# A change to a kernel

A Trainium2 kernel in raw Bass. Each change is traced through the code before it is run; then its result is given, and at the end why.

## The inputs

From the reference program:

~~~python
D_MODEL = 1024
BATCH = 1
SEQ = 256
DEPTH = 4
CHUNK = 64
N_MIXERS = 3
EPS = 1e-6
N_FOX = (DEPTH + 2) // 3
N_S5 = (DEPTH + 1) // 3
N_POOL = DEPTH // 3
FOX_HEADS = 16
FOX_HEAD_DIM = D_MODEL // FOX_HEADS
Q_BLOCK = 128
FOX_IN = 3 * D_MODEL + FOX_HEADS
FORGET_BIAS_CENTER = 3.0
S5_GROUP = 16
S5_GROUPS = D_MODEL // S5_GROUP
S5_STATE = 64
S5_DT_MIN = 1e-3
S5_DT_MAX = 1e-1
POOL_WINDOWS = (2, 4, 8, 16)
POOL_GROUPS = len(POOL_WINDOWS)
POOL_WIDTH = D_MODEL // POOL_GROUPS
D_FF = -(-8 * D_MODEL // (3 * 256)) * 256
F32 = jnp.float32
DEPTH_2 = 2
ROPE_BASE = 10000.0
LN_EPS = 1e-5
NEG = -1e30
RET_HEADS = 4
RET_DIM = 64
RET_W = RET_HEADS * RET_DIM
MLA_HEADS = 8
MLA_NOPE = 64
MLA_ROPE = 32
MLA_V = 64
MLA_Q_RANK = 256
MLA_KV_RANK = 128
MLA_W = MLA_HEADS * MLA_V
MLSTM_HEADS = 4
MLSTM_DIM = 64
MLSTM_W = MLSTM_HEADS * MLSTM_DIM
MLSTM_CONV = 4
MIX_W = RET_W + MLA_W + MLSTM_W
D_IN = sum(IN_SIZES)
D_FF_2 = 2816
N_EXPERTS = 8
TOP_K = 2
D_FF_EXPERT = 3584
def setup_inputs(seed=0):
    out = dict(first_inputs(seed))
    for name, value in second_inputs(seed + 1).items():
        if name != "x":
            out[name + "_2"] = value
    return out
def setup_inputs(seed=0):
    import zlib
    import numpy as np
    out = dict(_drawn_inputs(seed))
    spreads = {}
    factors = {'s5_a_re': 62.792,
     'pool_b': 7.781,
     'ret_gn_w_2': 28.514,
     'mla_q_norm_w_2': 8.0,
     'mla_kv_norm_w_2': 8.0,
     'mlstm_conv_b_2': 8.0,
     'mlstm_b_i_2': 8.0,
     'mlstm_gn_w_2': 8.0,
     'ln1_w_2': 3.332,
     'ln1_b_2': 3.355,
     'ln2_w_2': 3.801,
     'ln2_b_2': 3.406}
    for name, (base, spread) in spreads.items():
        noise = np.random.default_rng([zlib.crc32(name.encode()), seed]).standard_normal(out[name].shape)
        drawn = base * np.exp(spread * noise) if base else spread * noise
        out[name] = jnp.asarray(drawn.astype(out[name].dtype))
    for name, factor in factors.items():
        out[name] = (out[name] * factor).astype(out[name].dtype)
    return out
~~~

## The kernel

This version passes the check below. Parts that the changes do not touch are left out, as marked.

~~~python
from contextlib import ExitStack
import numpy as np
import concourse.bass as bass
from concourse import mybir
P = 128
S = 256
TT = S // P
D = 1024
KD = D // P
DEPTH1 = 4
N_HEADS = 16
HD = 64
# ... lines 13 to 15 left out
G5, C5, P5 = 64, 16, 64
GPT = P // C5
# ... lines 18 to 31 left out
NCK, CK = 32, 8
# ... lines 33 to 44 left out
def constant_table():
# ... lines 46 to 61 left out
    def rope(half):
        inv = 10000.0 ** (-np.arange(half, dtype=np.float32) / np.float32(half))
# ... lines 64 to 87 left out
    half = np.where(np.arange(P) < 64, -1.0, 1.0)[:, None]
    early["half_sign"] = half
    early["turn_scale"] = -half * TWO_PI
    early["row_group"] = (np.arange(P)[:, None] // C5 == np.arange(GPT)[None, :]) * 1.0
    early["experts"] = np.tile(np.arange(N_EXP), (P, 1))
    early["chunk_tokens"] = np.tile(np.arange(NCK) * float(CK), (P, 1))
    early["own_channel"] = (np.arange(P)[:, None] % C5 == np.arange(C5)[None, :]) * 1.0
    pick = np.zeros((P, C5 + GPT * 2 * C5))
    for j in range(GPT):
        for c in range(C5):
            pick[j * C5 + c, C5 + 2 * C5 * j + c] = 1.0
# ... lines 99 to 132 left out
        reg, adds, before, rounds = self.loops.pop()
# ... lines 134 to 145 left out
def build(nc, inp, table, out):
# ... lines 147 to 149 left out
    with ctx:
        def sb(name, shape, dt=F32):
            return ctx.enter_context(nc.sbuf_tensor(name, shape, dt))
        def sem(name):
            return ctx.enter_context(nc.semaphore(name))
# ... lines 155 to 158 left out
        const = sb("const", [P, n_early])
# ... lines 160 to 166 left out
        ps = ctx.enter_context(nc.psum_tensor("ps", [P, 8, 512], F32))
        def cst(name, p=P, lo=0, n=None):
            a, width = const_at[name]
            if a >= n_early:
                a += LATE_AT - n_early
                return arena[0:p, a + lo:a + (width if n is None else lo + n)]
            return const[0:p, a + lo:a + (width if n is None else lo + n)]
        ident = cst("ident")
# ... lines 175 to 206 left out
        wT = cv(8, GPT, P)
        v_g = cv(8, GPT, CK, C5)
        k_all = cv(8, CK, C5)
        uT = cv(8, S)
        b_zip = cv(C5 + G5 * 2 * C5)
        cv.at = 25616
        s5p = cv(12, G5)
        a_re, a_im, dt5, mag, phi_hi, phi_lo, k_re, k_im, t0, t1, t2, t3 = (s5p[:, i, :] for i in range(12))
        mag8 = t0
        bb = b_zip[:, C5:].rearrange("p (g c) -> p g c", c=2 * C5)[:, :, 0:C5]
        bb_turn = k_all.rearrange("p a b c -> p (a b) c")
        c_T = uT.rearrange("p a b -> p (a b)").rearrange("p (a k n) -> p a k n", a=2, k=8)
        b_own = arena[:, 14592:15616].rearrange("p (g c) -> p g c", c=C5)
        b_other = arena[:, 15616:16640].rearrange("p (g c) -> p g c", c=C5)
        c_in = arena[:, 16640:18688].rearrange("p (a k n) -> p a k n", a=2, k=8)
        lam_in = arena[:, 18688:18944].rearrange("p (a n) -> p a n", a=2)
        p_re, p_im = (arena[:, i * 576:(i + 1) * 576].rearrange("p (k g) -> p k g", g=G5) for i in range(2))
        p_tmp = arena[:, 1152:1664].rearrange("p (a n) -> p a n", a=2)
        d_own = arena[:, 1664:1792].rearrange("p (k c) -> p k c", c=C5)
        turn_n = arena[:, 0:2048].rearrange("p (g n) -> p g n", n=NCK)
        whole_n = arena[:, 2048:4096].rearrange("p (g n) -> p g n", n=NCK)
        mag_n = whole_n
        part_a = arena[:, 0:1024].rearrange("p (a n) -> p a n", a=2)
        part_b = arena[:, 1024:2048].rearrange("p (a n) -> p a n", a=2)
        cos_n, sin_n, z_n = (ring[:, i, 4096:6144].rearrange("p (k n) -> p k n", k=4) for i in range(3))
        u_ck = xT.rearrange("p a b -> p (a b)").rearrange("p (j t n) -> p j t n", j=GPT, t=8)
        y_rows = xT.rearrange("p a b -> p (a b)").rearrange("p (i t j c) -> p i t j c", i=2, t=CK, j=GPT)
# ... lines 234 to 241 stand in the diff
        row_tmp = cv(2, D)
        rowv = arena[:, 15360:17408].rearrange("p (a n) -> p a n", a=2)
        r_qk = arena[:, 0:1024].rearrange("p (a n) -> p a n", a=4)
        r_v = arena[:, 1024:1536].rearrange("p (a n) -> p a n", a=2)
        r_g = arena[:, 1536:2048].rearrange("p (a n) -> p a n", a=2)
        m_qk = arena[:, 5120:6144].rearrange("p (a n) -> p a n", a=4)
        m_v = arena[:, 6144:6664].rearrange("p (a h n) -> p a h n", a=2, h=4)
        m_o = arena[:, 6664:7176].rearrange("p (a n) -> p a n", a=2)
        gates = arena[:, 7176:9224].rearrange("p (a n) -> p a n", a=8)
        q_mla = arena[:, 5120:7168].rearrange("p (a n) -> p a n", a=8)
        k_mla = arena[:, 7168:9216].rearrange("p (a n) -> p a n", a=8)
        v_mla = arena[:, 9224:10248].rearrange("p (a n) -> p a n", a=2)
        cT = arena[:, 10248:11016].rearrange("p (a n) -> p a n", a=3)
        hn = arena[:, 13312:14336].rearrange("p (a n) -> p a n", a=16)
        tmp_a = arena[:, 14336:15360]
        last_slot = arena[:, LATE_AT:LATE_AT + SLOT]
        def tmp_sq(i, n):
            return tmp_a[:, i * S:i * S + n]
        c_rows = arena[:, 0:768].rearrange("p (a n) -> p a n", a=2)
        kr_T = arena[:, 768:1024]
        vec_ml = small[:, 64:240]
        cv = Carve()
        acc = cv(TT, D)
        cv(2, NSUB * S), cv(2, NSUB * S)
        perm = cv(N_EXP, TT, CAP)
        perm_w = cv(N_EXP, TT, CAP)
        gate_T = cv(N_EXP, S)
# ... lines 269 to 279 left out
        def expert_slot(n):
            return ring[:, n, :] if n < RING else last_slot
        loaded = [sem(f"slot_loaded{i}") for i in range(RING)]
        released = [sem(f"slot_released{i}") for i in range(RING)]
        const_loaded = sem("const_loaded")
        x_loaded = sem("x_loaded")
        bias_loaded = sem("bias_loaded")
        vec_loaded = sem("vec_loaded")
        x_ready = sem("x_ready")
        full_act = sem("psum_full_for_act")
        full_dve = sem("psum_full_for_dve")
        drained_act = sem("act_drained_psum")
        drained_dve = sem("dve_drained_psum")
        act_to_dve = sem("act_result_for_dve")
        dve_to_act = sem("dve_result_for_act")
        dve_to_pe = sem("dve_result_for_pe")
        act_step = sem("act_step_done")
        dve_step = sem("dve_step_done")
        gate_full = sem("gate_full")
        up_full = sem("up_full")
        silu_ready = sem("silu_ready")
        hid_ready = sem("hidden_ready")
        act_to_pe = sem("act_result_for_pe")
        s5_loaded = sem("s5_parameters_loaded")
        c_ready = sem("s5_output_rows_ready")
        turned_ready = sem("s5_input_maps_ready")
        turned_full = sem("s5_input_maps_turned")
# ... lines 307 to 312 stand in the diff
        S5_LOADS = 16 * 11
        ex_loaded = [sem(f"expert_gate_up_loaded{i}") for i in range(RING + 1)]
        ex_down_loaded = [sem(f"expert_down_loaded{i}") for i in range(RING + 1)]
        ex_released = [sem(f"expert_gate_up_released{i}") for i in range(RING + 1)]
        ex_down_released = [sem(f"expert_down_released{i}") for i in range(RING + 1)]
        rows_loaded = sem("row_vectors_loaded")
        rows_used = sem("row_vectors_used")
        overflow_ready = sem("overflow_flag_ready")
        router_loaded = sem("router_loaded")
        late_step = sem("dve_late_step_done")
        late_to_act = sem("last_variance_for_act")
        late_to_dve = sem("last_deviation_for_dve")
        out_stored = sem("out_stored")
        MAGIC = 1.5 * 2.0 ** 23
        PI = 3.1415925
        TWO_PI_HI, TWO_PI_LO = 6.28125, 2 * np.pi - 6.28125
        block = ctx.enter_context(nc.Block())
        gu1 = inp["ffn_w_gate_up"]
        FFNS = {("a", i): (gu1[i, :, 0:D_FF], gu1[i, :, D_FF:2 * D_FF], inp["ffn_w_down"][i]) for i in range(DEPTH1)}
        FFNS["b"] = (inp["ffn_w_gate_2"][0], inp["ffn_w_up_2"][0], inp["ffn_w_down_2"][0])
        N_CH = D_FF // FC
        @block.sync
        def _(sp):
            t = Tally()
            use = [0]
            sp.dma_start(x[:, :, :], inp["x"][0].rearrange("(t p) d -> p t d", p=P)).then_inc(x_loaded, 16)
            sp.dma_start(const[:, :], table[:, 0:n_early]).then_inc(const_loaded, 16)
# ... lines 340 to 446 left out
        def _(act):
# ... lines 448 to 460 left out
            def then(ins):
                ins.then_inc(act_step, 1)
                act.wait_ge(act_step, t.up("act_step"))
            def drain(ins):
                ins.then_inc(drained_act, 1)
                return t.up("drained_act")
# ... lines 467 to 475 left out
            def xT_banks(g, for_dve=False):
                for j in (0, 2):
                    full()
                    for kk in range(2):
                        k = 2 * j + kk
                        ins = act.activation(xT[:, k, :], ps[:, j, kk * S:(kk + 1) * S], ACT.Copy,
# ... lines 482 to 495 left out
            def s5_maps(c):
# ... lines 497 to 503 left out
                if c >= 3:
                    T = c - 3
                    act.wait_ge(turned_full, T + 1)
                    b = 2 * ((c - 1) % 2)
                    act.activation(wT[:, T, :, :].rearrange("p (b j) n -> p b (j n)", b=2), ps[:, b:b + 2, :], ACT.Copy)\
                       .then_inc(turned_kept, 1)
            def fox(j):
# ... lines 511 to 515 left out
                then(act.activation(f_buf[0:16, 1, :], f_buf[0:16, 1, :], ACT.Exp, scale=-1.0))
                act.activation(f_buf[0:16, 1, :], f_buf[0:16, 1, :], ACT.Ln, bias=one[0:16]).then_inc(act_to_dve, 1)
                for i in range(4):
                    full()
                    drain(act.activation(qT[:, 2 * i:2 * i + 2, :],
                                         ps[:, (5 + i) % 8, :].rearrange("p (a b) -> p a b", b=S), ACT.Copy,
                                         scale=HD ** -0.5))
                attend(8)
            def attend(pairs):
                for i in range(pairs + 1):
                    if i < pairs:
                        act.wait_ge(dve_to_act, t.up("dve_to_act"))
                        for r in range(2):
                            for q, (a, b) in enumerate(((0, P), (P, 3 * P))):
                                c = 16 + 8 * (i % 2) + 2 * q + r
                                ins = act.activation(prob[:, i % 2, r, a:b], prob[:, i % 2, r, a:b], ACT.Exp,
                                                     bias=small[:, c:c + 1], accum_out=small[:, c + 4:c + 5])
                        ins.then_inc(act_to_dve, 1)
                    if i >= 1:
                        full()
                        drain(act.activation(probT[:, (i - 1) % 2, :, :], ps[:, 4:6, 0:3 * P], ACT.Copy))
            def s5():
                rms_xT(3, VEC_AT["mix_norm_g"] + KD)
                act.wait_ge(dve_to_act, t.up("dve_to_act"))
                turns = turn_n.rearrange("p (k g) n -> p k (g n)", k=4)
                act.activation(sin_n, turns, ACT.Sin, scale=cst("turn_scale"))
                then(act.activation(cos_n, turns, ACT.Sin, scale=TWO_PI / 2))
                then(act.activation(cos_n, cos_n, ACT.Square))
# ... lines 544 to 558 stand in the diff
                    act.activation(part_b[0:64, p % 2, :], z_n[64:P, p, :], ACT.Copy)
                    act.activation(part_b[64:P, p % 2, :], z_n[0:64, p, :], ACT.Copy).then_inc(act_to_dve, 1)
                def short_part(p):
                    full()
                    drain(act.activation(uT[:, 2 * p:2 * p + 2, :].rearrange("p a n -> p (a n)"), ps[:, p, :], ACT.Copy))
                swap(0)
                swap(1)
                other_half(0)
                swap(2)
                other_half(1)
                swap(3)
                other_half(2)
                short_part(0)
                other_half(3)
                for p in (1, 2, 3):
                    short_part(p)
                for i in range(2):
                    full()
                    drain(act.activation(y_rows[:, i, :, 0:4, :].rearrange("p t j c -> p j t c"),
                                         ps[:, 4 + 2 * i, :].rearrange("p (j t c) -> p j t c", j=4, t=CK), ACT.Copy))
                act.wait_ge(dve_to_act, t.up("dve_to_act"))
                act.activation(gT[:, 0:4, :], gT[:, 0:4, :], ACT.Gelu_apprx_tanh)
                act.wait_ge(dve_to_act, t.up("dve_to_act"))
                act.activation(gT[:, 4:8, :], gT[:, 4:8, :], ACT.Gelu_apprx_tanh).then_inc(act_to_pe, 1)
                for c in range(2):
                    for i in range(TT):
                        full()
# ... lines 586 to 609 left out
            def hybrid(l):
                xT_banks(None)
                full()
                drain(act.activation(r_qk, ps[:, 4:6, :].rearrange("p b (a n) -> p (b a) n", a=2), ACT.Copy))
                for i in range(TT):
                    full()
                    act.activation(r_v[:, i, :], ps[:, 6 + i, 0:S], ACT.Copy)
                    drain(act.activation(r_g[:, i, :], ps[:, 6 + i, S:2 * S], ACT.Silu))
                for i in range(TT):
                    full()
                    act.activation(m_v[:, i, :, 0:HD], ps[:, 4 + i, 0:S].rearrange("p (h n) -> p h n", n=HD), ACT.Copy)
# ... lines 621 to 635 left out
                for i in range(TT):
                    full()
                    ins = act.activation(c_rows[:, i, :], ps[:, i, 0:384], ACT.Copy)
                    act.wait_ge(drained_act, drain(ins))
                full()
                drain(act.activation(kr_T[64:96, :], ps[64:96, 2, 0:S], ACT.Copy))
# ... lines 642 to 648 left out
                for c in range(3):
                    src = ps[:, 6 + c // 2, (c % 2) * S:(c % 2 + 1) * S]
                    wv = v_col("mla_q_norm_w_2", 2 * l + c) if c < 2 else v_col("mla_kv_norm_w_2", l)
                    ins = act.activation(cT[:, c, :], src, ACT.Copy, scale=wv)
# ... lines 653 to 655 left out
                for n, b in enumerate((0, 1, 2, 4)):
                    full()
                    drain(act.activation(q_mla[0:96, 2 * n:2 * n + 2, :], ps[0:96, b, :].rearrange("p (a n) -> p a n", a=2),
                                         ACT.Copy, scale=MLA_SCALE))
                full()
                for c in range(4):
                    name, dst = ("ret_gn_w_2", c) if c < 2 else ("mlstm_gn_w_2", 4 + c)
                    ins = act.activation(mixT[:, dst, :], ps[:, 5 + c // 2, (c % 2) * S:(c % 2 + 1) * S], ACT.Copy,
                                         scale=v_col(name, 2 * l + c % 2))
                drain(ins)
                for n in range(4):
                    full()
                    drain(act.activation(k_mla[0:HD, 2 * n:2 * n + 2, :],
                                         ps[0:HD, (0, 1, 2, 4)[n], :].rearrange("p (a n) -> p a n", a=2), ACT.Copy))
# ... lines 670 to 679 left out
            def moe_pass():
                def xe_copy(e):
                    full()
                    drain(act.activation(xe_two[:, e % 2].rearrange("p (b a) n -> p b (a n)", b=2), ps[:, 6:8, 0:4 * CAP],
                                         ACT.Copy))
                def y_rows_copy():
                    full()
                    drain(act.activation(y_e[0:CAP, :].rearrange("p (b n) -> p b n", b=2), ps[0:CAP, 2:4, :], ACT.Copy))
# ... lines 688 to 693 left out
                for e in range(N_EXP):
# ... lines 695 to 706 left out
                    drain(act.activation(yT_e.rearrange("p (b a) n -> p b (a n)", b=2), ps[:, 4:6, 0:4 * CAP], ACT.Copy))
                y_rows_copy()
            xT_banks(None)
            act.wait_ge(dve_to_act, t.up("dve_to_act"))
            act.activation(route[:, 9, :, 0:1], route[:, 9, :, 0:1], ACT.Exp).then_inc(act_to_dve, 1)
            moe_pass()
            act.wait_ge(overflow_ready, 1)
            more = act.value_load(overflow[0:1, 0:1], min_val=0, max_val=1)
            with act.If(more > 0):
                for _ in range(1, PASSES):
                    moe_pass()
            act.wait_ge(late_to_act, 1)
            act.activation(small[:, 4:6], small[:, 44:46], ACT.Sqrt, bias=eps2).then_inc(late_to_dve, 1)
            act.wait_ge(x_ready, 14)
            act.dma_start(out[0].rearrange("(t p) d -> p t d", p=P), x[:, :, :]).then_inc(out_stored, 16)
        @block.gpsimd
        def _(pool):
            pool.wait_ge(x_ready, 1)
            n = 0
            br, bi = (inp[k][0].rearrange("g p c -> p g c") for k in ("s5_b_re", "s5_b_im"))
            cr, ci = (inp[k][0].rearrange("(k g) c p -> (g c) k p", g=GPT) for k in ("s5_c_re", "s5_c_im"))
            loads = [(b_own[0:64], br), (b_own[64:P], bi), (b_other[0:64], bi), (b_other[64:P], br),
                     (c_in[:, 0, :, 0:64], cr), (c_in[:, 0, :, 64:P], ci)]
            for half in (slice(0, 64), slice(64, P)):
                loads += [(lam_in[0:G5, 0, half], inp["s5_a_re"][0]), (lam_in[0:G5, 1, half], inp["s5_a_im"][0])]
            loads += [(dt5, inp["s5_log_dt"].broadcast_to([P, G5]))]
            for dst, src in loads:
                pool.dma_start(dst, src, allow_slow_non_contiguous=True).then_inc(s5_loaded, 16)
                n += 16
# ... lines 736 to 741 stand in the diff
            pool.dma_start(arena[:, LATE_AT:LATE_AT + n_const - n_early], table[:, n_early:n_const]).then_inc(late_loaded, 16)
            row(0, inp["pool_b"])
            row(1, inp["pool_scale"])
            pool.wait_ge(x_ready, 6)
            row(0, inp["final_norm_g"].rearrange("(o d) -> o d", o=1))
            for n, (wn, bn, l) in enumerate((("ln1_w_2", "ln1_b_2", 0), ("ln2_w_2", "ln2_b_2", 0),
                                             ("ln1_w_2", "ln1_b_2", 1), ("ln2_w_2", "ln2_b_2", 1))):
                pool.wait_ge(x_ready, 10 + n)
                row(0, inp[wn][l:l + 1, :])
                row(1, inp[bn][l:l + 1, :])
        @block.tensor
        def _(pe):
            t = Tally()
            use = [0]
            holder = {}
            def take():
                slot = use[0] % RING
                use[0] += 1
                pe.wait_ge(loaded[slot], t.up(f"loaded{slot}", 48))
                return slot
            def claim(*banks):
                for b in banks:
                    if b in holder:
                        pe.wait_ge(*holder.pop(b))
            def to_act(ins, *banks):
                ins.then_inc(full_act, 1)
                tk = (drained_act, t.up("drained_act"))
# ... lines 769 to 830 left out
            def ffn(plain=True, beside=None):
# ... lines 832 to 836 left out
                def gate_up(c):
# ... lines 838 to 840 left out
                    for half, full in ((0, gate_full), (1, up_full)):
                        w = ring[:, slot, half * 2048:(half + 1) * 2048].rearrange("p (k n) -> p k n", n=FC)
                        for s in range(NSUB):
                            ins = feats(ps[:, 2 * par + half, s * S:(s + 1) * S], w, s * P, P, xT)
# ... lines 845 to 882 left out
            def fox(j):
# ... lines 884 to 914 left out
                def score(i, r, o, q0, n):
# ... lines 916 to 918 left out
                    return pe.matmul(o, lhsT=ident[p0:p0 + HD, p0 + h:p0 + h + 1].to_broadcast([HD, P]),
# ... lines 920 to 936 left out
            def s5_maps(c):
                b = 2 * ((c - 1) % 2)
                if 3 <= c < N_CH:
                    T = c - 3
                    pe.wait_ge(turned_ready, T + 1)
                    for j in range(GPT):
                        ins = pe.transpose(ps[:, b + j // 4, (j % 4) * P:(j % 4 + 1) * P], wT[:, T, j, :], ident)
                    ins.then_inc(turned_full, 1)
                if c == N_CH:
                    pe.wait_ge(maps_ready, 1)
                    for T in range(8):
                        for half in range(2):
                            for q in range(4):
                                j = 2 * q + half
                                g = T * GPT + j
                                a = 2 * C5 * g + (0 if half else C5)
                                ins = pe.matmul(ps[32 * q:32 * q + 32, b + T // 4, (T % 4) * P:(T % 4 + 1) * P],
                                                lhsT=b_zip[:, a:a + 2 * C5],
                                                rhs=v_g[:, T, j, :, :].rearrange("p t c -> p (t c)"),
                                                start=(half == 0), stop=(half == 1))
                    ins.then_inc(kernel_full, 1)
            def s5():
                rms_xT()
                for c in range(2):
                    slot, w = wslot(512)
                    for m in range(4):
                        b = 4 + 2 * c + m // 2
                        if m % 2 == 0:
                            claim(b)
                        ins = feats(ps[:, b, (m % 2) * S:(m % 2 + 1) * S], w, m * P, P, xT)
                        if m % 2 == 1:
                            tk = to_act(ins, b)
# ... lines 969 to 975 stand in the diff
                        for q in range(4):
# ... lines 977 to 983 stand in the diff
                        tk = (to_act, to_dve)[j // 2 % 2](ins, j // 2)
                        if j == 5:
                            act_tk = tk
                pe.wait_ge(*act_tk)
                pe.wait_ge(*tk)
                for T in range(8):
                    p = T // 2
                    if T % 2 == 0:
                        claim(4 + p)
                    for j in range(GPT):
                        c0 = (T % 2) * S + j * NCK
                        for h in HALVES:
                            ins = pe.matmul(ps[h, 4 + p, c0:c0 + NCK], lhsT=wT[:, T, j, h], rhs=u_ck[:, j, T, :],
                                            start=True, stop=True)
                    if T % 2 == 0:
                        ins.then_inc(maps_used, 1)
                    else:
                        ins.then_inc(full_act, 1)
# ... lines 1002 to 1015 stand in the diff
                    claim(4 + 2 * i, 5 + 2 * i)
                    for j in range(GPT):
                        for q in range(4):
                            T = 4 * i + q
                            k, c0 = T // 2, (T % 2) * S + j * NCK
                            ins = pe.matmul(ps[32 * q:32 * q + 32, 4 + 2 * i + j // 4, (j % 4) * P:(j % 4 + 1) * P],
                                            lhsT=z_n[:, k, c0:c0 + NCK],
                                            rhs=v_g[:, T, j, :, :].rearrange("p t c -> p (t c)"), start=True, stop=True)
                        if j == 3:
                            a_tk = to_act(ins, 4 + 2 * i)
                    return a_tk, to_dve(ins, 5 + 2 * i)
                def turn_rows(i, tks):
                    for tk in tks:
                        pe.wait_ge(*tk)
                    claim(4 + 2 * i, 5 + 2 * i)
                    for k in range(CK):
                        ins = pe.transpose(ps[:, 4 + 2 * i + k // 4, (k % 4) * P:(k % 4 + 1) * P], y_rows[:, i, k, :, :].rearrange("p j c -> p (j c)"), ident)
                    to_dve(ins, 4 + 2 * i, 5 + 2 * i)
                for p in range(4):
                    short(p)
                tks = long(0)
                turn_rows(0, tks)
                tks = long(1)
                turn_rows(1, tks)
                pe.wait_ge(act_to_pe, t.up("act_to_pe"))
                for c in range(2):
                    for half in range(2):
                        slot, w = wslot(512)
                        for i in range(TT):
                            b = 4 * c + 2 * half + i
                            claim(b)
                            ins = rows(ps[:, b, :], gT, i, w, 0, 512)
                            if half:
# ... lines 1049 to 1123 left out
            def hybrid(l):
# ... lines 1125 to 1139 left out
                for c in range(2):
                    ins = pe.matmul(ps[:, c, :], lhsT=cst("ret_swap"),
# ... lines 1142 to 1190 left out
                for p, b0 in ((0, 6), (1, 0)):
                    claim(b0, b0 + 1)
                    for r in range(2):
                        h = 2 * p + r
                        for c0, n, kt in ((0, S, 0), (S, P, 1)):
                            o = ps[:, b0 + r, c0:c0 + n]
                            pe.matmul(o, lhsT=gates[0:4, 4, kt * P:(kt + 1) * P],
                                      rhs=ident[0:4, h:h + 1].to_broadcast([4, n]), start=True, stop=False)
                            ins = pe.matmul(o, lhsT=ident[0:4, h:h + 1].to_broadcast([4, P]),
# ... lines 1200 to 1226 left out
                sw = cst("mla_swap")[64:96, 64:96]
# ... lines 1228 to 1280 left out
            def moe_pass():
# ... lines 1282 to 1314 left out
                for e in range(N_EXP):
# ... lines 1316 to 1318 left out
                    def gate_up():
# ... lines 1320 to 1323 left out
                        for half in range(2):
                            w = expert_slot(slot)[:, half * 2048:(half + 1) * 2048].rearrange("p (k n) -> p k n", n=FC)
                            for s in range(NSUB):
                                c0 = (half * NSUB + s) * CAP
# ... lines 1328 to 1389 left out
            pe.matmul(pos[:, 0], lhsT=cst("before"), rhs=sel[:, 0], start=True, stop=True)
            pe.matmul(pos[:, 1], lhsT=cst("ones"), rhs=sel[:, 0], start=True, stop=False)
            pe.matmul(pos[:, 1], lhsT=cst("before"), rhs=sel[:, 1], start=False, stop=True)
            pe.matmul(pos[:, 2], lhsT=cst("ones"), rhs=sel[:, 0], start=True, stop=False)
            to_dve(pe.matmul(pos[:, 2], lhsT=cst("ones"), rhs=sel[:, 1], start=False, stop=True), 5)
# ... lines 1395 to 1401 left out
        def _(dve):
            t = Tally()
            def then(ins):
                ins.then_inc(dve_step, 1)
                dve.wait_ge(dve_step, t.up("dve_step"))
# ... lines 1407 to 1411 left out
            def drain(ins):
                ins.then_inc(drained_dve, 1)
                return t.up("drained_dve")
# ... lines 1415 to 1463 left out
            def fox(j):
# ... lines 1465 to 1472 left out
                then(dve.tensor_tensor_scan(negC[0:16, :], cst("ones", 16, 0, 1).to_broadcast([16, S]), f_buf[0:16, 3, :],
# ... lines 1474 to 1480 left out
            def attend(pairs, mask, o_of, beside=None):
                m = cst(mask).unsqueeze(1).to_broadcast([P, 2, 3 * P])
                for i in range(pairs + 2):
# ... lines 1484 to 1492 left out
                    if 1 <= i <= pairs:
# ... lines 1494 to 1497 left out
                        dve.tensor_tensor(prob[:, par, :, 0:P], prob[:, par, :, 0:P],
                                          small[:, c:c + 2].unsqueeze(2).to_broadcast([P, 2, P]), ALU.mult)
                        dve.tensor_tensor(prob[:, par, :, P:3 * P], prob[:, par, :, P:3 * P],
                                          small[:, c + 2:c + 4].unsqueeze(2).to_broadcast([P, 2, S]), ALU.mult)\
# ... lines 1502 to 1521 left out
            def s5_maps(c):
                tt, ts = dve.tensor_tensor, dve.tensor_scalar
                stt = dve.scalar_tensor_tensor
                def wide(v):
                    return v.unsqueeze(2).to_broadcast([P, G5, C5])
                def input_map(T):
                    gs = slice(T * GPT, (T + 1) * GPT)
                    o = wT[:, T, :, :].rearrange("p j (t c) -> p j t c", c=C5)
                    tmp = v_g[:, 7, :, :, :]
                    pr = p_re[:, 1:CK + 1, gs].rearrange("p t j -> p j t").unsqueeze(3).to_broadcast([P, GPT, CK, C5])
                    pi = p_im[:, 1:CK + 1, gs].rearrange("p t j -> p j t").unsqueeze(3).to_broadcast([P, GPT, CK, C5])
                    tt(o, pr, bb[:, gs, :].unsqueeze(2).to_broadcast([P, GPT, CK, C5]), ALU.mult)
                    then(tt(tmp, pi, bb_turn[:, gs, :].unsqueeze(2).to_broadcast([P, GPT, CK, C5]), ALU.mult))
# ... lines 1535 to 1537 left out
                def output_map(T):
                    gs = slice(T * GPT, (T + 1) * GPT)
                    o = v_g[:, T, :, :, :]
                    tmp = v_g[:, 7, :, :, :] if T < 7 else bb_turn.rearrange("p (j t) c -> p j t c", t=CK)
                    pr = p_re[:, 0:CK, gs].rearrange("p t j -> p j t").unsqueeze(3).to_broadcast([P, GPT, CK, C5])
                    pi = p_im[:, 0:CK, gs].rearrange("p t j -> p j t").unsqueeze(3).to_broadcast([P, GPT, CK, C5])
                    c0, c1 = (c_T[:, a, T, :].rearrange("p (j c) -> p j c", c=C5).unsqueeze(2).to_broadcast([P, GPT, CK, C5])
# ... lines 1545 to 1557 left out
                if c == 1:
# ... lines 1559 to 1582 left out
                    then(ts(t2, k_im, cst("half_sign"), None, ALU.mult))
                    then(ts(t3, k_re, cst("half_sign"), -1.0, ALU.mult, ALU.mult))
# ... lines 1585 to 1591 left out
                    then(tt(bb_turn, bb_turn, tmp, ALU.add))
                    then(tt(mag8, mag, mag, ALU.mult))
                    then(tt(mag8, mag8, mag8, ALU.mult))
                    then(tt(mag8, mag8, mag8, ALU.mult))
                    for n in (1, 2, 4):
                        xr, xi = (v[:, 1:n + 1, :] for v in (p_re, p_im))
                        yr, yi = (v[:, n:n + 1, :].to_broadcast([P, n, G5]) for v in (p_re, p_im))
                        q0, q1 = (p_tmp[:, a, 0:n * G5].rearrange("p (k g) -> p k g", g=G5) for a in range(2))
                        tt(q0, xr, yr, ALU.mult)
                        then(tt(q1, xi, yi, ALU.mult))
                        then(tt(p_re[:, n + 1:2 * n + 1, :], q0, q1, ALU.subtract))
                        tt(q0, xr, yi, ALU.mult)
                        then(tt(q1, xi, yr, ALU.mult))
                        then(tt(p_im[:, n + 1:2 * n + 1, :], q0, q1, ALU.add))
                if c == 2:
                    input_map(0)
                    input_map(1)
                if 3 <= c <= 8:
                    input_map(c - 1)
                    for T in {3: (0,), 4: (1,), 5: (2,), 6: (3, 4), 7: (5,), 8: (6, 7)}[c]:
                        output_map(T)
                if c == 8:
                    signal(maps_ready, 1)
                if c == N_CH - 1:
                    d5 = VEC_AT["s5_d"]
                    then(tt(d_own, vec[:, d5:d5 + 8].unsqueeze(2).to_broadcast([P, 8, C5]),
                            cst("own_channel").unsqueeze(1).to_broadcast([P, 8, C5]), ALU.mult))
# ... lines 1619 to 1625 stand in the diff
                def per_n(v):
                    return v.unsqueeze(2).to_broadcast([P, G5, NCK])
                toks = cst("chunk_tokens").unsqueeze(1).to_broadcast([P, G5, NCK])
                then(tt(turn_n, per_n(phi_hi), toks, ALU.mult))
                then(dve.tensor_scalar(whole_n, turn_n, MAGIC, MAGIC, ALU.add, ALU.subtract))
                then(tt(turn_n, turn_n, whole_n, ALU.subtract))
                then(tt(whole_n, per_n(phi_lo), toks, ALU.mult))
                then(tt(turn_n, turn_n, whole_n, ALU.add))
                then(dve.tensor_scalar(whole_n, turn_n, MAGIC, MAGIC, ALU.add, ALU.subtract))
                then(tt(turn_n, turn_n, whole_n, ALU.subtract))
                signal(dve_to_act, 1)
                then(dve.tensor_copy(mag_n, per_n(mag8)))
                then(dve.memset(mag_n[:, :, 0:1], 0.0))
                mag_p = mag_n.rearrange("p (k g) n -> p k (g n)", k=4)
                for b in (1, 3):
# ... lines 1641 to 1660 stand in the diff
                               (part_a[:, p % 2, :], part_b[:, p % 2, :], z_n[:, p, :]))
                    tt(part_a[:, p % 2, :], z_n[:, p, :], cos_n[:, p, :], ALU.mult)
                    then(tt(part_b[:, p % 2, :], part_b[:, p % 2, :], sin_n[:, p, :], ALU.mult))
                    dve.memset(z[:, :, 0:1], 0.0)
                    ins = tt(z[:, :, 1:NCK], a[:, :, 0:NCK - 1], b[:, :, 0:NCK - 1], ALU.subtract)
                    then(ins)
                    if p % 2:
                        signal(dve_to_pe, 1)
                back(0)
                back(1)
                forth(0)
                back(2)
                forth(1)
                back(3)
                forth(2)
                forth(3)
                for i in range(2):
                    full()
# ... lines 1679 to 1685 stand in the diff
                        signal(dve_to_act, 1)
                signal(dve_to_act, 1)
                for c in range(2):
                    for i in range(TT):
                        full()
                        dve.wait_ge(act_to_dve, t.up("act_to_dve"))
                        b = 4 * c + i
                        tt = dve.tensor_tensor
                        dve.wait_ge(drained_dve, drain(tt(glu[:, 2 * c + i, :], glu[:, 2 * c + i, :], ps[:, b, :], ALU.mult)))
                        xs = x[:, i, c * 512:(c + 1) * 512]
                        ins = tt(xs, xs, glu[:, 2 * c + i, :], ALU.add)
                ins.then_inc(x_ready, 1)
            def pool():
                dve.wait_ge(late_loaded, 16)
                for g, w in enumerate(WINDOWS):
                    src = xT[:, 2 * g:2 * g + 2, :]
                    cur, sh = src, 1
                    while sh < w:
                        nxt = pool_s[:, (sh.bit_length() - 1) % 2, :, :]
                        dve.tensor_copy(nxt[:, :, 0:sh], cur[:, :, 0:sh])
                        then(dve.tensor_tensor(nxt[:, :, sh:S], cur[:, :, sh:S], cur[:, :, 0:S - sh], ALU.add))
                        cur, sh = nxt, 2 * sh
                    then(dve.tensor_tensor(cur, cur, cst(f"pool{w}").unsqueeze(1).to_broadcast([P, 2, S]), ALU.mult))
                    ins = dve.tensor_tensor(mixT[:, 2 * g:2 * g + 2, :], cur, src, ALU.subtract)
                    if g < len(WINDOWS) - 1:
                        then(ins)
                ins.then_inc(dve_to_pe, 1)
# ... lines 1713 to 1766 left out
                def then(ins):
                    ins.then_inc(late_step, 1)
                    dve.wait_ge(late_step, t.up("late_step"))
# ... lines 1770 to 1795 left out
            def hybrid(l):
# ... lines 1797 to 1801 left out
                dve.wait_ge(drained_dve, drain(tt(ta, ps[:, 0:2, :].rearrange("p b (a n) -> p (b a) n", a=2),
                                                  cst("ret_sin").unsqueeze(1).to_broadcast([P, 4, S]), ALU.mult)))
                then(tt(r_qk, r_qk, cst("ret_cos").unsqueeze(1).to_broadcast([P, 4, S]), ALU.mult))
# ... lines 1805 to 1823 left out
                then(dve.tensor_tensor_scan(g[:, 3, :], cst("ones", 4, 0, 1).to_broadcast([4, S]), g[:, 7, :], 0.0,
# ... lines 1825 to 1829 left out
                for p in range(2):
                    full()
                    ins = tt(prob[:, p], ps[:, 2 * p:2 * p + 2, 0:3 * P],
                             cst("ret_decay", P, 2 * p * 384, 768).rearrange("p (a n) -> p a n", a=2), ALU.mult)
# ... lines 1834 to 1838 left out
                mm = cst("mlstm_mask").unsqueeze(1).to_broadcast([P, 2, 3 * P])
# ... lines 1840 to 1856 left out
                for i in range(TT):
# ... lines 1858 to 1864 left out
                    ins = tt(hn[:, 8 + 4 * i:12 + 4 * i, :], num,
                             vec_ml[:, 24 + 4 * i:28 + 4 * i].unsqueeze(2).to_broadcast([P, 4, HD]), ALU.mult)
# ... lines 1867 to 1875 left out
                def wide(v):
                    return v.unsqueeze(2).to_broadcast([P, 16, HD])
# ... lines 1878 to 1887 left out
                cos, sin = cst("mla_cos")[64:96], cst("mla_sin")[64:96]
# ... lines 1889 to 1893 left out
                dve.tensor_copy(k_mla[64:96, :, :], kt_.unsqueeze(1).to_broadcast([32, 8, S]))
                for n, b in enumerate((7, 3, 5, 6)):
# ... lines 1896 to 1898 left out
                    drain_and(tt(qt, ps[64:96, b, :].rearrange("p (a n) -> p a n", a=2),
                                 sin.unsqueeze(1).to_broadcast([32, 2, S]), ALU.mult))
                    then(tt(o, o, cos.unsqueeze(1).to_broadcast([32, 2, S]), ALU.mult))
# ... lines 1902 to 1920 left out
            def moe_pass(b):
                if b > 0:
                    then(dve.tensor_scalar(route[:, 7], route[:, 7], float(CAP), None, ALU.subtract))
                for e in range(N_EXP):
                    for i in range(TT):
                        place = cst("places")
# ... lines 1927 to 1967 left out
            for i in range(TT):
                dve.tensor_scalar(oh1[:, i, :], cst("experts"), ixf[:, i, 0:1], None, ALU.is_equal)
                ins = dve.tensor_scalar(oh2[:, i, :], cst("experts"), ixf[:, i, 1:2], None, ALU.is_equal)
# ... lines 1971 to 2010 left out
~~~

## The check

Each version is built for the chip and then run in the instruction-level simulator with its race detector on. The run must end, and the outputs must be finite and agree with the reference within bounds. A version can fail by a data race, a semaphore race, a deadlock, NaN or inf, wrong values, a read of memory that it has not written, or a refusal by the build. The simulator fills memory that was never written with NaN and refuses most reads of bytes that still belong to an earlier tile.

## Change 1, to the kernel above

~~~diff
--- before.py
+++ after.py
@@ -234,8 +234,7 @@
         gT = v_g.rearrange("p a b c d -> p (a b c d)")[:, 0:2048].rearrange("p (a b) -> p a b", b=S)
         turned_s = b_zip[:, 0:2048].rearrange("p (k n) -> p k n", k=4)
         glu = arena[:, 2048:4096].rearrange("p (a n) -> p a n", a=4)
-        def by_chunk(v):
-            return v.rearrange("p a (n t) -> p a n t", t=CK)
+        u_by = uT.rearrange("p a (t n) -> p a t n", t=CK)
         cv = Carve()
         cv(TT, D)
         pool_s = cv(2, 2, S)
@@ -307,6 +306,7 @@
         turned_kept = sem("s5_input_maps_kept")
         maps_ready = sem("s5_output_maps_ready")
         kernel_full = sem("s5_short_kernels_full")
+        kernel_ready = sem("s5_short_kernels_ready")
         maps_used = sem("s5_input_maps_used")
         spread_ready = sem("s5_short_kernels_spread")
         late_loaded = sem("late_constants_loaded")
@@ -544,15 +544,15 @@
                 act.activation(cos_n, cos_n, ACT.Identity, scale=-2.0, bias=one).then_inc(act_to_dve, 1)
                 for i in range(4):
                     full()
-                    drain(act.activation(uT[:, 2 * i:2 * i + 2, :], ps[:, 4 + i, :].rearrange("p (a b) -> p a b", b=S),
-                                         ACT.Copy))
+                    drain(act.activation(u_by[:, 2 * i:2 * i + 2].rearrange("p a t n -> p a n t"),
+                                         ps[:, 4 + i, :].rearrange("p (a n t) -> p a n t", a=2, t=CK), ACT.Copy))
                 for b in (0, 2):
                     full()
                     drain(act.activation(u_ck[:, 2 * b:2 * b + 2, :, :].rearrange("p j t n -> p (j t n)"), ps[:, b, :],
                                          ACT.Copy))
                 def swap(p):
                     full()
-                    act.activation(turned_s[0:64, p, :], ps[64:P, 4 + p, :], ACT.Copy)
+                    act.activation(turned_s[0:64, p, :], ps[64:P, 4 + p, :], ACT.Copy).then_inc(maps_used, 1)
                     act.activation(turned_s[64:P, p, :], ps[0:64, 4 + p, :], ACT.Copy).then_inc(act_to_dve, 1)
                 def other_half(p):
                     act.wait_ge(dve_to_act, t.up("dve_to_act"))
@@ -736,6 +736,13 @@
             assert n == S5_LOADS, n
             pool.dma_start(router.rearrange("p (k e) -> p k e", e=N_EXP),
                            inp["moe_router_2"][0].rearrange("(k p) e -> p k e", p=P)).then_inc(router_loaded, 16)
+            pool.wait_ge(kernel_ready, 1)
+            for T in range(8):
+                pool.wait_ge(maps_used, T + 1)
+                pool.tensor_tensor(wT[:, T, :, :].rearrange("p j n -> p (j n)").rearrange("p (t j c) -> p t j c", j=GPT, c=C5),
+                                   k_all[:, T, :, :].unsqueeze(2).to_broadcast([P, CK, GPT, C5]),
+                                   cst("row_group").unsqueeze(1).unsqueeze(3).to_broadcast([P, CK, GPT, C5]), ALU.mult)\
+                    .then_inc(spread_ready, 1)
             def row(k, src):
                 pool.dma_start(rowv[:, k, :], src.broadcast_to([P, D])).then_inc(rows_loaded, 16)
             pool.wait_ge(x_ready, 4)
@@ -969,7 +976,6 @@
                     release(slot)
                 pe.wait_ge(*tk)
                 claim(0, 1, 2, 3)
-                u_by = by_chunk(uT)
                 a0 = const_at["pick"][0]
                 for j in range(GPT):
                     for half in range(2):
@@ -977,7 +983,7 @@
                             a = a0 + 2 * C5 * j + (0 if half else C5)
                             ins = pe.matmul(ps[32 * q:32 * q + 32, j // 2, (j % 2) * S:(j % 2 + 1) * S]
                                             .rearrange("p (t n) -> p t n", n=NCK),
-                                            lhsT=const[:, a:a + 2 * C5], rhs=u_by[:, :, :, CK - 1 - (2 * q + half)],
+                                            lhsT=const[:, a:a + 2 * C5], rhs=u_by[:, :, CK - 1 - (2 * q + half), :],
                                             start=(half == 0), stop=(half == 1))
                             carry(ins)
                     if j % 2:
@@ -1002,14 +1008,14 @@
                         holder[4 + p] = (drained_dve, t.up("drained_dve"))
                 def short(p):
                     claim(p)
-                    pe.wait_ge(spread_ready, p + 1)
                     for T in (2 * p, 2 * p + 1):
-                        o = ps[:, p, (T % 2) * S:(T % 2 + 1) * S].rearrange("p (n t) -> p n t", t=CK)
+                        pe.wait_ge(spread_ready, T + 1)
+                        o = ps[:, p, (T % 2) * S:(T % 2 + 1) * S]
                         for k in range(CK):
                             for h in HALVES:
-                                ins = pe.matmul(o[h, :, k:CK], lhsT=wT[:, T, :, :].rearrange("p j n -> p (j n)")
+                                ins = pe.matmul(o[h, k * NCK:S], lhsT=wT[:, T, :, :].rearrange("p j n -> p (j n)")
                                                 [:, k * P + h.start:k * P + h.stop],
-                                                rhs=u_by[:, T, :, 0:CK - k], start=(k == 0), stop=(k == CK - 1))
+                                                rhs=uT[:, T, 0:S - k * NCK], start=(k == 0), stop=(k == CK - 1))
                     return to_act(ins, p)
                 def long(i):
                     pe.wait_ge(dve_to_pe, t.up("dve_to_pe"))
@@ -1619,7 +1625,7 @@
                     dve.wait_ge(kernel_full, 1)
                     b = 2 * ((N_CH - 1) % 2)
                     then(dve.tensor_copy(k_all.rearrange("p (b k) t c -> p b (k t c)", b=2), ps[:, b:b + 2, :]))
-                    then(tt(k_all[:, :, 0, :], k_all[:, :, 0, :], d_own, ALU.add))
+                    tt(k_all[:, :, 0, :], k_all[:, :, 0, :], d_own, ALU.add).then_inc(kernel_ready, 1)
             def s5():
                 tt = dve.tensor_tensor
                 rms_xT(VEC_AT["mix_norm_g"] + KD)
@@ -1641,20 +1647,13 @@
                     full()
                     drain(dve.tensor_copy(u_ck[:, 2 * b:2 * b + 2, :, :].rearrange("p j t n -> p (j t n)"), ps[:, b, :]))
                 dve.wait_ge(act_to_dve, t.up("act_to_dve"))
-                def spread(T):
-                    return tt(wT[:, T, :, :].rearrange("p j n -> p (j n)").rearrange("p (t j c) -> p t j c", j=GPT, c=C5),
-                              k_all[:, T, :, :].unsqueeze(2).to_broadcast([P, CK, GPT, C5]),
-                              cst("row_group").unsqueeze(1).unsqueeze(3).to_broadcast([P, CK, GPT, C5]), ALU.mult)
                 def back(p):
-                    dve.wait_ge(maps_used, p + 1)
-                    spread(2 * p)
                     dve.wait_ge(act_to_dve, t.up("act_to_dve"))
                     drain(tt(part_a[:, p % 2, :], ps[:, 4 + p, :], cos_n[:, p, :], ALU.mult))
                     then(tt(part_b[:, p % 2, :], turned_s[:, p, :], sin_n[:, p, :], ALU.mult))
                     then(tt(part_a[:, p % 2, :], part_a[:, p % 2, :], part_b[:, p % 2, :], ALU.add))
                     dve.tensor_tensor_scan(z_n[:, p, :], mag_p[:, p, :], part_a[:, p % 2, :], 0.0, ALU.mult, ALU.add)\
                        .then_inc(dve_to_act, 1)
-                    spread(2 * p + 1).then_inc(spread_ready, 1)
                 def forth(p):
                     dve.wait_ge(act_to_dve, t.up("act_to_dve"))
                     a, b, z = (v.rearrange("p (g n) -> p g n", n=NCK) for v in
@@ -1679,7 +1678,8 @@
                     drain(dve.tensor_copy(y_rows[:, i, :, 4:8, :].rearrange("p t j c -> p j t c"),
                                           ps[:, 5 + 2 * i, :].rearrange("p (j t c) -> p j t c", j=4, t=CK)))
                     full()
-                    o, u = (by_chunk(v[:, 4 * i:4 * i + 4, :]) for v in (gT, uT))
+                    o = gT[:, 4 * i:4 * i + 4, :].rearrange("p a (n t) -> p a n t", t=CK)
+                    u = u_by[:, 4 * i:4 * i + 4].rearrange("p a t n -> p a n t")
                     y = ps[:, 4 + 2 * i:6 + 2 * i, :].rearrange("p b (t q n) -> p q n (b t)", q=4, n=NCK)
                     drain(tt(o, y, u, ALU.add))
                     if i == 0:
~~~

### Trace

1. The hunks in order.
 - Hunk 1 drops `by_chunk` and adds `u_by`, a view of uT as `p a t n` (t=8, n=32).
 - Hunk 2 adds the semaphore kernel_ready.
 - Hunk 3: ACT writes uT time-major from banks 4 to 7, and the first activation of `swap(p)` increments maps_used.
 - Hunk 4: the Pool queue waits kernel_ready, then for T=0..7 waits `maps_used, T + 1`, multiplies into wT[:, T] and increments spread_ready.
 - Hunks 5 and 6: the PE drops its own u_by and indexes t in dim 2.
 - Hunk 7: `short(p)` waits `spread_ready, T + 1` per T and uses contiguous column ranges.
 - Hunk 8: the k_all add increments kernel_ready in place of `then`.
 - Hunk 9: DVE loses `spread`, its maps_used waits and its spread_ready increments.
 - Hunk 10: the final add uses the new views.

2. Is the new uT layout consistent? ACT writes `u_by[:, 2 * i:2 * i + 2]` viewed as `p a n t`, shape [128,2,32,8], from a bank viewed as `p (a n t)`, also [128,2,32,8]. The pick matmul reads `u_by[:, :, CK - 1 - (2 * q + half), :]`, [128,8,32], into a 256-column output viewed as (8,32). For q=0, half=0 that is t=7, as before. Shapes and meaning agree.

3. Short kernels. With t outside, `o[h, k * NCK:S]` covers t=k..7 and `uT[:, T, 0:S - k * NCK]` covers t=0..7-k. For k=0 that is 256 columns each, for k=3 160 each, for k=7 columns 224:256 against 0:32. The k=0 matmul starts the group over all 256 columns, so later ones accumulate onto written bits. T=2p+1 restarts the bank's bits, but the T=2p group is finished and the Trainium skill's PSUM page says bits, not data, are cleared. The arithmetic is right.

4. The result path. `short_part(p)` copies bank p flat into uT[:, 2p:2p+2], so that block becomes the short result in (t n) order. Only short(p) reads those two rows of uT, and it has completed before full_act allows the copy. Hunk 10 reads `u_by[:, 4 * i:4 * i + 4]` as `p a n t`, [128,4,32,8]; y is `p q n (b t)`, [128,4,32,8]; o is gT in token order. These match.

5. Is the Pool instruction legal? wT, k_all and row_group are all SBUF, fp32, and the operand shapes [128,8,8,16] are those DVE used. GpSimd has no PSUM operand here. row_group is filled in `early`, so `cst` gives const. Each of the eight cores handles its own 16 partitions, and no Pool multiply reads what an earlier one wrote, so the skill's warning on consecutive Pool instructions is not triggered.

6. Who writes k_all before Pool reads it? DVE copies from PSUM under `then`, adds d_own, and that add carries `.then_inc(kernel_ready, 1)`. Pool waits for 1. The in-place add is ordered after the copy by `then`, so the removed `then` leaves no exposed DVE reader. Later owners of the bytes follow through PE's wait on spread_ready 8.

7. Removed DVE neighbours. The order stays back(0), back(1), forth(0), back(2), and so on. The scan of back(0) reads part_a[0]; forth(0), which rewrites part_a[0], waits act_to_dve, which ACT's `other_half(0)` raises after waiting for dve_to_act from that scan. back(2) rewrites part_a[0] after forth(0) ends in `then`. ACT's act_to_dve sequence, swap 0, swap 1, other 0, swap 2, still matches DVE's waits. Nothing here needed the spread as a spacer.

8. Can Pool block for ever? It sits before `pool.wait_ge(x_ready, 4)` and needs kernel_ready once and maps_used up to 8. The PE block is printed as unchanged: `if T % 2 == 0: ins.then_inc(maps_used, 1)`, else full_act. That is four increments (T=0,2,4,6). The ACT swaps add four more. The total is 8, so the last wait, `maps_used, 8`, is met. ACT swaps need full_act from PE's T=1,3,5,7, none of which depends on Pool. No cycle.

9. But maps_used now has two incrementing engines. Which increment meets each wait? Pool T=0 waits for 1, which only PE T=0 can supply first. Pool T=1 waits for 2. One way is PE T=0 plus ACT swap(0). Another is PE T=0 plus PE T=2. Is PE T=2 held behind swap(0)? Its group starts with `claim(5)`, and bank 5's holder comes from the earlier uT evacuation, not from swap(0), which reads bank 4. After T=1 PE goes on with only that claim. So PE T=2's increment and swap(0)'s increment are unordered, on two engines.

10. A middle trip. PE may finish T=0,2,4,6 and hold maps_used at 4 with no swap done; or PE 0, swap 0, PE 2, swap 1 may arrive in turn. Pool's wait for 4 is met in one case by PE T=6 and in the other by swap(1). The waits 2 to 7 are all of this kind. Only wait 8, which needs everything, and wait 1 are unambiguous.

11. Does this reach the data? Let a be the PE increments and b the ACT ones. An ACT swap p requires T=2p+1 complete, and PE completes matmuls in program order, so a+b never exceeds the number of finished T groups. A wait of T+1 therefore implies groups 0..T are finished and the write into wT[:, T] is after PE's read. The values stay right. The flaw is not in bytes but in the semaphore: the same wait can be satisfied by different increments of engines that nothing orders. The check counts a semaphore race as a failure independently of values.

12. Remaining places. PE's `short` waits spread_ready T+1, incremented only by Pool in order, so it is clean. kernel_ready has one increment. Short banks 0..3 are drained before `pe.wait_ge(*act_tk)` and `pe.wait_ge(*tk)` pass. Whether by_chunk is used in omitted lines cannot be seen.

13. Weighing. Arithmetic, layout, legality and termination hold. The one defect is maps_used, raised by both PE's even groups and ACT's swaps with no order between PE T=2p+2 and swap(p), while Pool waits on intermediate values. It is present in the structure on every schedule, and a race detector that examines semaphores should report it at Pool's second wait. The forecast is a semaphore race; the residual chance of passing rests on a detector that accepts the implied bound of step 11.

Verdict before the run: it fails with a semaphore race (chance of passing: 14 in 100).

### Result

The version failed with a semaphore race.

~~~text
SemaphoreRace: Pool (I-4391) waits for semaphore $133 s5_input_maps_used >= 2, which can be met by Activation (I-2775) (incremented it to 2) and also by PE (I-5750) (incremented it to 3): on hardware the wait may pass after either.
~~~

## Trying a fix

Step 9 found this: Pool I-4391 is the T=1 wait for `s5_input_maps_used` >= 2, Activation I-2775 is likely `swap(0)`, taking it to 2, and PE I-5750 likely group T=2, taking it to 3. Each engine needs its own counter; that also mends step 10's later waits.

~~~diff
--- before.py
+++ after.py
@@ -309,4 +309,5 @@
         kernel_ready = sem("s5_short_kernels_ready")
         maps_used = sem("s5_input_maps_used")
+        odd_used = sem("s5_odd_input_maps_used")
         spread_ready = sem("s5_short_kernels_spread")
         late_loaded = sem("late_constants_loaded")
@@ -553,5 +554,5 @@
                 def swap(p):
                     full()
-                    act.activation(turned_s[0:64, p, :], ps[64:P, 4 + p, :], ACT.Copy).then_inc(maps_used, 1)
+                    act.activation(turned_s[0:64, p, :], ps[64:P, 4 + p, :], ACT.Copy).then_inc(odd_used, 1)
                     act.activation(turned_s[64:P, p, :], ps[0:64, 4 + p, :], ACT.Copy).then_inc(act_to_dve, 1)
                 def other_half(p):
@@ -739,5 +740,5 @@
             pool.wait_ge(kernel_ready, 1)
             for T in range(8):
-                pool.wait_ge(maps_used, T + 1)
+                pool.wait_ge((maps_used, odd_used)[T % 2], T // 2 + 1)
                 pool.tensor_tensor(wT[:, T, :, :].rearrange("p j n -> p (j n)").rearrange("p (t j c) -> p t j c", j=GPT, c=C5),
                                    k_all[:, T, :, :].unsqueeze(2).to_broadcast([P, CK, GPT, C5]),
~~~

PE alone now raises `maps_used`, for T=0, 2, 4, 6, and ACT alone raises `odd_used`, once per swap after `full()` for T=2p+1. Pool waits for 1 to 4 on each in turn, so every count has one meaning and covers the read of `wT[:, T]`. Both totals reach 4, and no swap depends on Pool, so no cycle arises. What remains is one more semaphore and a possible second fault around the Pool multiplies that the first report hid. Chance of passing: 85 in 100.

The patched version passed the check.

The pass confirms that one incrementing engine per semaphore removes the race, and that no second fault shows in the simulator; the patched version was not run on a chip. The patch cures the fault and keeps the change. It orders a little more than the bytes need: Pool's odd T now always waits for `swap(p)`. For T=1, 3, 5 the next even PE increment, `maps_used` at 2, 3, 4, would serve; T=7 has no such increment.

## Why change 1 failed

An increment that a wait did not count is safe when it is ordered after the wait, or after the increments that the wait counted. In the run Pool's wait for 2 counted PE's T=0 and `swap(0)`. PE's increment to 3, likely T=2, is ordered after neither the wait nor `swap(0)`, so it could have met the wait in place of `swap(0)`.

In the passing kernel PE alone raised `maps_used`; `spread(2 * p)` waited `maps_used, p + 1`, and `spread(2 * p + 1)` stood after the act_to_dve wait for `swap(p)`.

On a chip the bytes look safe (not run): `swap(p)` follows group 2p+1, so the count never exceeds finished groups, and the TensorE page says matmuls complete in program order. A count of T+1 means groups 0 to T are done. Only the checker objects.

The trace in hindsight. The forecast was right. Step 9 decided it; step 11 correctly bounds the count.

Step 10's example for the wait for 4 holds, but its last two sentences go too far: the race is in waits 2 to 6. `swap(3)` follows every other increment, since it needs T=7 complete and follows the other swaps on ACT. The wait for 7 therefore always counts the four PE increments and swaps 0 to 2, whichever of them lands last, and the one left over is safe.

Step 4 has a false sentence: "Only short(p) reads those two rows of uT". The pick matmuls read all eight rows earlier through `u_by[:, :, CK - 1 - (2 * q + half), :]`, and the final DVE add reads them after the copy; the pick matmuls finish before short(p) in PE order, so its conclusion stands.

Step 6's "Later owners of the bytes follow" rests on left-out lines. Step 12 admits the same for `by_chunk`. The patched version's pass shows that in the simulator the new layout, the Pool multiply, the kernel_ready handover and the removed DVE waits are accepted together; no run tested them one by one.

To carry over. When an increment on another engine is added to an existing semaphore, check at each wait whether every increment that it does not count is ordered after the wait, or after all the increments that it counts, even if the total and the data order come out right. Two engines may share a semaphore where that holds.
